# A change to a kernel

A Trainium2 kernel in raw Bass. Each change is traced through the code before it is run; then its result is given, and at the end why.

## The inputs

From the reference program:

~~~python
D_MODEL = 1024
BATCH = 1
SEQ = 512
DEPTH = 2
HEAD_DIM = 64
ATTN_W = D_MODEL // 2
N_Q_HEADS = ATTN_W // HEAD_DIM
N_KV_HEADS = N_Q_HEADS // 4
GQA_GROUP = N_Q_HEADS // N_KV_HEADS
KV_W = N_KV_HEADS * HEAD_DIM
CONV_W = D_MODEL // 4
CONV_HEADS = CONV_W // HEAD_DIM
CONV_K = 3
FFT_W = D_MODEL // 4
FFT_GROUP_DIM = 64
FFT_GROUPS = FFT_W // FFT_GROUP_DIM
MIX_W = ATTN_W + CONV_W + FFT_W
IN_SIZES = (ATTN_W, KV_W, KV_W, ATTN_W, CONV_W, CONV_W, CONV_W, CONV_W, FFT_W, FFT_W)
IN_W = sum(IN_SIZES)
GRID_W = 64
ROPE_THETA = 10000.0
ROPE_HALF = HEAD_DIM // 2
Q_BLOCK = 128
RMS_EPS = 1e-6
LN_EPS = 1e-5
DEEPNORM_ALPHA = (2 * DEPTH) ** 0.25
DEEPNORM_BETA = (8 * DEPTH) ** -0.25
ADA_SCALE = 0.1
N_EVEN = (DEPTH + 1) // 2
N_ODD = DEPTH // 2
D_FF = 2816
FFN_RES = 0.5
NORM_EPS = 1e-6
CHUNK = 64
CONV_W_2 = 4
GLA_HEADS = 4
GLA_DK = 64
GLA_DV = 128
GLA_LORA = 16
GLA_GATE_NORM = 16.0
GLA_QK = GLA_HEADS * GLA_DK
GLA_V = GLA_HEADS * GLA_DV
GDN_HEADS = 4
GDN_DK = 128
def setup_inputs(seed=0):
    out = dict(first_inputs(seed))
    for name, value in second_inputs(seed + 1).items():
        if name != "x":
            out[name + "_2"] = value
    return out
def setup_inputs(seed=0):
    import zlib
    import numpy as np
    out = dict(_drawn_inputs(seed))
    spreads = {}
    factors = {'b_ada': 4.133,
     'q_gain': 8.0,
     'k_gain': 8.0,
     'rwkv_a0_2': 3.509,
     'rwkv_k_k_2': 12.143,
     'rwkv_ln_w_2': 2.96,
     'rwkv_ln_b_2': 6.693,
     'lru_ba_2': 64.0,
     'lru_bx_2': 45.066,
     'lru_conv_b_2': 3.206}
    for name, (base, spread) in spreads.items():
        noise = np.random.default_rng([zlib.crc32(name.encode()), seed]).standard_normal(out[name].shape)
        drawn = base * np.exp(spread * noise) if base else spread * noise
        out[name] = __import__('jax').numpy.asarray(drawn.astype(out[name].dtype))
    for name, factor in factors.items():
        out[name] = (out[name] * factor).astype(out[name].dtype)
    return out
~~~

## The kernel

This version passes the check below. Parts that the changes do not touch are left out, as marked.

~~~python
from contextlib import ExitStack
import numpy as np
import concourse.bass as bass
from concourse import mybir
F32 = mybir.dt.float32
F32R = mybir.dt.float32r
ALU = mybir.AluOpType
ACT = mybir.ActivationFunctionType
AX_X = mybir.AxisListType.X
P = 128
D = 1024
T = 512
# ... lines 13 to 24 left out
LEAD = 3
# ... lines 26 to 28 left out
GA0, GC0, GF0, K0, Q0, V0, FU0, N_FIRST = 0, 4, 6, 8, 9, 13, 20, 22
CU, CC, CB = (14, 17), (15, 18), (16, 19)
ROPED = (K0, Q0, Q0 + 1, Q0 + 2, Q0 + 3)
# ... lines 32 to 39 left out
             **{U_DV + h: (8 + h, DV + h) for h in range(4)}}
U_SOLVE, U_STATE = 22, 25
GLR_ROW, DA_ROW, DB_ROW = 0, 32, 64
LX0, R0, RK0, RV0, WA0, GL0, N_ODD = 0, 0, 4, 8, 12, 13, 22
U_WA, U_K, U_V, U_GL, U_R, U_LY = 4, 5, 9, 13, 14, 18
SHIFTED = {U_WA: WA0, U_GL: GL0, **{U_K + j: RK0 + j for j in range(4)}, **{U_R + j: R0 + j for j in range(4)},
           **{U_V + j: RV0 + j for j in range(4)}}
STREAM = []
for _l in range(DEPTH):
    STREAM += [(f"first{_l}", N_FIRST, "k"), (f"firstout{_l}", KT, "k")]
for _i in range(DEPTH):
    for _j in range(2):
        for _q, _half in enumerate(HALVES):
            STREAM += [(f"ffn{_i}{_j}{_q}", 2 * _half, "k"), (f"down{_i}{_j}{_q}", 2 * KT, f"d{_q}")]
        if _j == 0:
            STREAM += [(f"mix{_i}", (N_EVEN, N_ODD)[_i % 2], "k"), (f"mixout{_i}", KT, "k")]
UNIT0, _n = {}, 0
for _name, _count, _kind in STREAM:
    UNIT0[_name] = _n
    _n += _count
N_UNITS = _n
IN_ARRAY, _m = {}, {"k": 0, "d0": 0, "d1": 0}
WIDTH = {"k": UNIT, "d0": HALVES[0] // 2 * P, "d1": HALVES[1] // 2 * P}
UNIT_WIDTH = []
for _name, _count, _kind in STREAM:
    IN_ARRAY[_name] = _m[_kind]
    _m[_kind] += _count
    UNIT_WIDTH += [WIDTH[_kind]] * _count
VECS = [("c", 8), ("bada", 48), ("qg", 2), ("kg", 2), ("cw", 12), ("lng", 16), ("lnb", 16),
        ("nw", 96), ("lorab", 2), ("glan", 1), ("gdnconv", 48), ("alog", 4), ("dtb", 4), ("gdnn", 1),
        ("mu", 14), ("w0", 4), ("a0", 4), ("kk", 4), ("ka", 4), ("rk", 4), ("lnw", 4), ("lnbb", 4),
        ("lconv", 16), ("lconvb", 4), ("lba", 4), ("lbx", 4), ("lam", 4),
        ("eps6", 1), ("eps6x4", 1), ("eps5", 1), ("epsg", 1), ("one", 1)]
VCOL, _n = {}, 0
for _name, _count in VECS:
    VCOL[_name] = _n
    _n += _count
# ... lines 77 to 83 stand in the diff
    _n += _count
NC = _n
SMALLS = [("fmix", 2 * 2 * P), ("lora", 2 * P), ("wa2", 4 * P), ("g2", 4 * P), ("lwa", 4 * P), ("lwx", 4 * P)]
SCOL, _n = {}, 0
for _name, _count in SMALLS:
    SCOL[_name] = _n
    _n += _count
NS = _n
def step_counter(name, sem, known, seen):
    count = [0]
    def signal(step=None):
        count[0] += 1
        if step is not None:
            assert (name, step) not in seen, step
            seen[name, step] = count[0]
        return sem, 1
    def so_far():
        return sem, count[0]
    def done(*step):
        return sem, known.get((name, step if len(step) > 1 else step[0]), 1)
    return signal, so_far, done
def write_program(nc, known, x_in, w_k, w_d0, w_d1, w_shift, w_ada, c_in, vec_in, cst_in, small_in, dft_in, out):
    with ExitStack() as ctx:
        def sb(name, shape, dt=F32):
            return ctx.enter_context(nc.sbuf_tensor(name, shape, dt))
        def sem(name):
            return ctx.enter_context(nc.semaphore(name))
        X = sb("residual", [P, KT, T])
        with nc.sbuf_tensor("work", [P, 48, T], F32) as BIG:
            pass
        HID = sb("hidden", [P, 24, T], F32R)
        sb("outputs", [P, 8, T])
        H = sb("normed", [P, 2 * KT, T], F32R)
        RING = sb("ring", [P, SLOTS, UNIT])
        WH = sb("weights_high", [P, SPLIT, UNIT], F32R)
        WL = sb("weights_low", [P, SPLIT, UNIT], F32R)
        CST = sb("constants", [P, NC])
        VEC = sb("vectors", [P, NV])
        SMALL = sb("small_weights", [P, NS])
        GATE = sb("silu_gate", [P, 4, T])
        RSTD = sb("rstd", [P, 2, T])
        MOD = sb("modulation", [P, 2, 24])
        SHIFT = sb("bias_offset", [P, 2 + KT])
        STAT = sb("softmax_stats", [P, 4, 32])
        LRUV = sb("lru_vectors", [P, 16])
        STATE = sb("state", [P, 4 * P])
        NORM = sb("norm_columns", [P, 12])
        PS = [ctx.enter_context(nc.psum_tensor(f"bank{i}", [P, T], F32)) for i in range(8)]
        w_loaded = [sem(f"w_loaded{i}") for i in range(SLOTS)]
        unit_high = sem("unit_high")
        unit_split = sem("unit_split")
        unit_used = sem("unit_used")
        vectors_in = sem("vectors_in")
        start_in = sem("start_in")
        x_loaded = [sem(f"x_loaded{i}") for i in range(4)]
        shift_in = [sem(f"shift_in{i}") for i in range(4)]
        c_copies_in = sem("c_copies_in")
        c_again_in = sem("c_again_in")
        scale_in = [sem(f"scale_in{u}") for u in range(KT)]
        ada_in = [sem(f"ada_in{i}") for i in range(8)]
# ... lines 144 to 149 stand in the diff
        act_signal, act_so_far, act_done = step_counter("act", sem("act_steps"), known, seen)
        dve_signal, dve_so_far, dve_done = step_counter("dve", sem("dve_steps"), known, seen)
        pool_signal, pool_so_far, pool_done = step_counter("pool", sem("pool_steps"), known, seen)
        def v(name, j=0):
            return VEC[:, VCOL[name] + j:VCOL[name] + j + 1]
        def cst(name, a=0, b=None):
            c, n = CCOL[name]
            return CST[:, c + a:c + (n if b is None else b)]
        def tile(i):
            return BIG[:, i, :]
        def by_tt(ap):
            return ap.rearrange("p (t c) -> p t c", t=TT)
        def by_chunk(ap):
            return ap.rearrange("p (n c) -> p n c", c=CH)
        def mask4(name):
            return cst(name).unsqueeze(1).broadcast_to([P, TT, P])
        def mask_chunks(name):
            return cst(name + "c").unsqueeze(1).broadcast_to([P, 4, CH])
        def compact(norm):
            return norm[0] in ("post", "pln") or norm == ("ln", 1) or norm[0] == "pre" and norm[1].startswith("mix")
        def col(tt, w=P):
            return slice(tt * w, tt * w + w)
        def loaded(u):
            return w_loaded[u % SLOTS], 16 * (u // SLOTS + 1)
        COUNT = {name: count for name, count, _ in STREAM}
        COPIED, n_copied = {}, 0
        for name, count, _ in STREAM:
            if name.startswith(("first", "mix")):
                COPIED[name] = n_copied
                n_copied += count
        def dense_bank(name, j):
            if name.startswith("firstout"):
                return PS[(1, 2, 3, 4, 5, 0)[j % 6]]
            if name == "mixout1":
                return PS[1 + j % 6]
            if name.startswith("first"):
# ... lines 186 to 193 left out
        def raw(j):
            return (cst("cos"), cst("sin"))[j % 2]
        def cumulated(j):
            return (tile(12), tile(23), tile(22), cst("sel"))[j]
        def gelu_input(i):
            return (raw(U_LY), raw(U_LY + 1), cst("sel"), tile(12))[i]
# ... lines 200 to 206 left out
        for q, half in enumerate(HALVES):
            FFN_GROUPS += [("pair", q, p, w) for p in range(half) for w in range(2)]
# ... lines 209 to 233 left out
        def ada_chunk(m):
            first = 0 if SCALE1 + 4 <= m < GATE1 else 24
            return BIG[:, first + 2 * (m % 4):first + 2 + 2 * (m % 4), :]
# ... lines 237 to 246 left out
        GSQ = [tile(25), tile(26), tile(27), cst("sel")]
        def gla_state(j, c):
            return tile(28 + 2 * j + (c - 1) // 4)[:, col((c - 1) % 4)]
        GC_ROWS, FADE = [cst("cos"), cst("sin")], [cst("sel"), STATE[:]]
        LOWER, SCORE, STATE_KEPT = [tile(28), tile(29)], [tile(30), tile(31)], tile(27)
        DXS, DXT = [tile(25), tile(26)], [cst("cos"), cst("sin")]
        DNT, DNXS = [tile(9), tile(10)], [cst("sel"), STATE[:]]
# ... lines 254 to 267 left out
        Z = [tile(40), tile(41), cst("sin"), cst("sel")]
# ... lines 269 to 327 left out
        def _(pool):
# ... lines 329 to 343 left out
            def dft_load(l):
                pool.wait_ge(tile_copied, COPIED[f"first{l}"] + N_FIRST)
# ... lines 346 to 362 left out
        def _(pe):
            def mm(o, lhsT, rhs, start=True, stop=True):
                return pe.matmul(o, lhsT, rhs, start=start, stop=stop, skip_group_check=True)
            def step(ins, *name):
                ins.then_inc(*pe_signal(name if len(name) > 1 else name[0]))
# ... lines 368 to 467 left out
                    step(ins, "meanspread", norm)
                    spread(norm)
                    stay_busy(PS[5], T, T // 2)
                else:
                    pe.wait_ge(*act_done("sq", norm, 6))
                    token_columns(PS[7], tile(6), True)
                    pe.wait_ge(*dve_done("qsum", norm))
                    token_columns(PS[7], tile(0), False)
                    pe.wait_ge(*dve_done("rsum", norm))
                    step(token_columns(PS[5], tile(17), True, True), "offset", norm)
                    step(mm(PS[6][:], cst("onesD"), tile(17)), "mean", norm)
                    pe.wait_ge(*act_done("sq", norm, KT - 1))
                    step(token_columns(PS[7], tile(7), False, True), "ms", norm)
                    spread(norm)
                    stay_busy(PS[5], *([T] * 4 if norm == ("pln", DEPTH - 1) else [T // 2]))
            def token_major(name, t0, n, bank):
                for t in range(n):
                    pe.wait_ge(tile_copied, COPIED[name] + t0 + t + 1)
                    for tt in range(TT):
                        ins = pe.transpose(PS[bank + t][:, col(tt)], tile(t0 + t)[:, col(tt)], cst("ident"))
                    step(ins, "turn", name, t)
            def first_block(l):
                name = f"first{l}"
                u0, c0 = UNIT0[name], COPIED[name]
                def part(j, a, b):
                    o, wh, wl = dense_bank(name, j)[:], WH[:, (u0 + j) % SPLIT, :], WL[:, (u0 + j) % SPLIT, :]
                    if a == 0:
                        pe.wait_ge(unit_split, u0 + j + 1)
                        if j >= FILLING + 2:
                            pe.wait_ge(tile_copied, c0 + j - 1)
                        elif FILLING > j >= 4:
                            pe.wait_ge(tile_copied, c0 + j - 3)
                    for k in range(a, b):
                        ins = product(o, wh[:, col(k)], wl[:, col(k)], H[:, k, :], H[:, KT + k, :], k == 0, k == KT - 1)
                    if b == KT:
                        ins.then_inc(unit_used, 1)
# ... lines 504 to 514 stand in the diff
                if l == 0:
                    pe.wait_ge(consts_in, 32)
                for j in range(K0 + 1, FILLING):
                    part(j, 0, 4)
                    if j - K0 - 1 < 5:
                        rms(j - K0 - 1)
# ... lines 521 to 528 stand in the diff
                        part(FILLING + at // KT, at % KT, at % KT + 1)
                def scores(p):
                    t, qt = p // 4, p % 4
                    pe.wait_ge(*dve_done("rope", l, t + 1))
                    if p == 0:
                        pe.wait_ge(*act_done("turn", name, 0))
                    if p >= 2:
                        pe.wait_ge(*act_done("exp", l, p - 2, 1))
                    if p >= 6 and p % 4 == 2:
                        pe.wait_ge(*dve_done("yattn", l, t - 1))
                    for s in range(2):
                        r = slice(64 * s, 64 * s + 64)
                        ins = mm(PS[2 * (p % 2) + s][:], tile(Q0 + t)[r, col(qt)], tile(K0)[r, :])
                    step(ins, "score", l, p)
                def turn(p, s):
                    pe.wait_ge(*dve_done("probs", l, p, s))
                    if p:
                        pe.wait_ge(*act_done("pT", l, p - 1, s))
                    else:
                        pe.wait_ge(tile_copied, c0 + FILLING)
                    for st in range(TT):
                        ins = pe.transpose(PS[4 + s][:, col(st)], probs(p, s)[:, col(st)], cst("ident"))
                    step(ins, "turned", l, p, s)
                def values(t):
                    pe.wait_ge(*act_done("pT", l, 4 * t + 3, 1))
                    if t < 3:
                        pe.wait_ge(*act_done("exp", l, 4 * t + 4, 0))
                    for st in range(TT):
                        for s in range(2):
                            ins = mm(PS[0][64 * s:64 * s + 64, :], tile(V0)[:, st * P + 64 * s:st * P + 64 * s + 64],
                                     tile(24 + 4 * s + st), start=(st == 0), stop=(st == TT - 1))
                    step(ins, "attn", l, t)
                def fourier_mix():
                    pe.wait_ge(tile_copied, c0 + FU0 + 1)
                    fm = SMALL[:, SCOL["fmix"] + l * 2 * P:SCOL["fmix"] + (l + 1) * 2 * P]
                    mm(PS[6][:, 0:2 * P], cst("c64"), fm)
                    step(mm(PS[6][:, 2 * P:4 * P], cst("s64"), fm), "fmix", l)
# ... lines 566 to 641 left out
            def ffn(f):
# ... lines 643 to 652 left out
                for q, half in enumerate(HALVES):
                    u0 = UNIT0[f"ffn{f}{q}"]
                    first = 0
                    if q == 0:
# ... lines 657 to 661 left out
                        first = LEAD
                    for j in range(first, 2 * half):
# ... lines 664 to 670 left out
                    u0, n = UNIT0[f"down{f}{q}"], half // 2
                    for t in range(KT - 2 if q == 1 else KT):
                        bank_free("down", q, t)
                        for part in range(2):
# ... lines 675 to 677 left out
                            for k in range(n):
# ... lines 679 to 681 left out
                                ins = product(o, wh[:, col(k)], wl[:, col(k)], HID[:, x, :], HID[:, 12 + x, :],
                                              x == 0, x == half - 1)
# ... lines 684 to 720 left out
            def last_tiles(f):
# ... lines 722 to 734 left out
                if f == LAST:
                    products(6, 0, 0)
                    step(products(6, 1, 0), "half", f, 6, 0)
                    products(7, 0, 0)
                    step(products(7, 1, 0), "half", f, 7, 0)
                    products(6, 0, 1)
                    mean_square(f, 0)
                    step(products(6, 1, 1), "half", f, 6, 1)
                    spread_half(f, 0)
                    products(7, 0, 1)
                    step(products(7, 1, 1), "half", f, 7, 1)
# ... lines 746 to 748 left out
                else:
                    products(6, 0, 0)
                    products(6, 0, 1).then_inc(unit_used, 1)
                    step(products(6, 1, 0), "half", f, 6, 0)
                    products(7, 0, 0)
                    step(products(7, 1, 0), "half", f, 7, 0)
# ... lines 755 to 759 left out
            def last_mix_tiles(f, banks_copied):
# ... lines 761 to 772 left out
                step(products(6, 0, 0, KT), "half", f, 6, 0)
                step(products(7, 0, 0, KT), "half", f, 7, 0)
# ... lines 775 to 779 left out
            def even_mixer():
# ... lines 781 to 799 left out
                def decay_inputs():
                    pe.wait_ge(*act_done("gate", 1))
                    pick = cst("ident", DA_ROW, DA_ROW + 64).rearrange("p (w x) -> p w x", w=2)[:, :, 0:4]
                    for tt in range(TT):
                        ins = mm(PS[7][:, 8 * tt:8 * tt + 8].rearrange("p (w h) -> p w h", w=2), tile(SM)[:, col(tt)], pick)
                    step(ins, "small")
                def decay_sums():
# ... lines 807 to 809 left out
                    mm(PS[7][:, 16:32], cst("blk1"), small(C_G))
                    for r in range(2):
                        ins = mm(PS[7][:, 32 + 16 * r:48 + 16 * r],
                                 cst("blk1", CH * r, CH * r + 1).broadcast_to([P, P]), small(C_G))
# ... lines 814 to 889 left out
                def decay_rows(g):
                    pe.wait_ge(*act_done("glasq", g))
                    pe.wait_ge(*dve_done("gcrows", g))
                    mm(PS[3 + g][:], cst("blk1"), GC_ROWS[g], stop=False)
# ... lines 894 to 1113 left out
            def odd_projection():
# ... lines 1115 to 1148 left out
                def key_squares():
                    pe.wait_ge(*act_done("rgate", 2))
                    for j in range(4):
                        pe.wait_ge(*act_done("kksq", j))
                        ins = mm(PS[6][32 * j:32 * j + 32, :], cst("blk1")[:, 32:96:2], tile(22 + j))
                    step(ins, "kk2")
                def key_roots(j):
# ... lines 1156 to 1158 left out
                    step(mm(PS[6 + j % 2][:], cst("pick")[:, col(j)], tile(22)), "kroot", j)
                def bonus(j):
                    pe.wait_ge(*dve_done("bonus0", j))
                    step(mm(PS[4 + j][:], cst("blk1"), GATE[:, j, :]), "bonus", j)
# ... lines 1163 to 1191 left out
            def rwkv():
# ... lines 1193 to 1311 left out
                def group_norm(tt, stage):
                    if stage == 0:
# ... lines 1314 to 1316 left out
                        step(mm(PS[0].rearrange("p (j c) -> p j c", j=4), cst("blk64"), BIG[:, 0:4, col(tt)]), "gmean", tt)
                    elif stage == 1:
                        pe.wait_ge(*act_done("gsq", tt))
                        for j in range(4):
                            ins = mm(PS[0][32 * j:32 * j + 32, 0:P], cst("blk64")[:, 32:96:2], tile(22)[:, col(j)])
                        step(ins, "gvar", tt)
                    elif stage == 2:
                        pe.wait_ge(*dve_done("grstd", tt))
                        for j in range(4):
                            ins = mm(PS[0][:, col(j)], cst("pick")[:, col(j)], tile(12)[:, 0:P])
# ... lines 1327 to 1356 left out
                for half in range(2):
                    a, b = 2 * half, 2 * half + 1
                    to_sum(a)
                    to_sum(b)
                    for level in range(1, LEVELS):
                        c = level - 1
                        together = half == 1 and c < 4
# ... lines 1364 to 1423 left out
        def _(act):
# ... lines 1425 to 1480 left out
            def junction(f):
# ... lines 1482 to 1484 left out
                def squared(t, h):
# ... lines 1486 to 1489 left out
                    else:
                        act.wait_ge(*pe_done("half", f, t, 0))
# ... lines 1492 to 1536 left out
                    if name.startswith("firstout"):
                        l = int(name[8])
                        if j == 4:
                            act.wait_ge(*pe_done("mean4", ("pln", l)))
                            a(tile(18), PS[6][:], ACT.Copy, "mean4", ("pln", l), scale=2.0, chain=False)
                            shifted_squares(0, l)
                            shifted_squares(1, l)
                        elif j == 5:
                            for k in (2, 3, 4):
                                shifted_squares(k, l)
                        elif j == 6:
                            shifted_squares(5, l)
                            shifted_squares(6, l)
                        elif j == 7:
                            root_table()
            def square_of_output(norm, k, source):
                if k == 0:
                    a(GATE[:, 2, :], source, ACT.Square, "osq", norm, 0, chain=False)
                else:
                    if k >= 3:
                        act.wait_ge(*dve_done("total", norm, k - 2))
                    a(GATE[:, k % 2, :], source, ACT.Square, "osq", norm, k, chain=False)
            def pre_norm(name, w, after):
                for k in range(KT):
                    act.wait_ge(*after(k))
                    a(H[:, k, :], X[:, k, :], ACT.Copy, "t", name, k, scale=v("nw", w * 8 + k), chain=False)
                    a(tile(k), X[:, k, :], ACT.Square, "sq", name, k, chain=False)
            def turned(name, t0, n, bank):
                for t in range(n):
                    act.wait_ge(*pe_done("turn", name, t))
                    a(tile(t0 + t), PS[bank + t][:], ACT.Copy, "turn", name, t, chain=False)
            def first_block(l):
                name = f"first{l}"
                u0, c0 = UNIT0[name], COPIED[name]
                def evict(j, func):
                    act.wait_ge(unit_used, u0 + j + 1)
                    if K0 <= j < V0:
# ... lines 1574 to 1583 stand in the diff
                        a(tile(17 + i), PS[6][:], ACT.Sqrt, "rsd", l, i, bias=v("eps6"), chain=False)
                    elif j == V0:
                        turned(name, V0, 1, 1)
                def turned_probs(p, s):
                    act.wait_ge(*pe_done("turned", l, p, s))
                    if p % 4 == 0 and p:
                        act.wait_ge(*pe_done("attn", l, p // 4 - 1))
                    a(BIG[:, 24 + 4 * s:28 + 4 * s, col(p % 4)], by_tt(PS[4 + s][:]), ACT.Copy, "pT", l, p, s, chain=False)
                def ft(tt):
                    act.wait_ge(*pe_done("ft", l, tt))
                    a(tile(TURNED_BY_FT[tt]), PS[6 + tt][:], ACT.Copy, "ft", l, tt, chain=False)
                def high_of_output(k):
                    act.wait_ge(*(dve_done("yattn", l, k) if k < 4 else dve_done("conv", l, k - 4) if k < 6 else
                                  dve_done("four", l, k - 6)))
                    a(H[:, k, :], tile(Y_FIRST[k]), ACT.Copy, "t", f"firstout{l}", k, chain=False)
                for p in range(PAIRS + 1):
                    if p % 2 == 0 and 2 <= p <= 12:
                        if p == 2:
                            act.wait_ge(*dve_done("rope", l, 4))
                        evict(FILLING + p // 2 - 1, ACT.Copy)
                    if p == 12:
                        act.wait_ge(*dve_done("conv", l, 1))
                        act.wait_ge(*pe_done("fmix", l))
                        a(GATE[:, 2, :], PS[6][:], ACT.Copy, "fmix", l, chain=False)
                    for s in range(2):
                        if p < PAIRS:
                            act.wait_ge(*dve_done("negmax", l, p, s))
                            if p >= 2:
                                act.wait_ge(*pe_done("turned", l, p - 2, s))
                            w = 2 * p + s
                            a(probs(p, s), PS[2 * (p % 2) + s][:], ACT.Exp, "exp", l, p, s, bias=STAT[:, 1, w:w + 1],
                              scale=0.125, accum=STAT[:, 2, w:w + 1], chain=False)
                    for s in range(2):
                        if p:
                            turned_probs(p - 1, s)
                        if p == 13:
                            ft(s)
# ... lines 1621 to 1627 left out
            def ffn(f):
                for q, half in enumerate(HALVES):
# ... lines 1630 to 1634 left out
                    for p in range(half):
# ... lines 1636 to 1928 left out
            def rwkv():
# ... lines 1930 to 1949 left out
                for half in range(2):
                    for level in range(1, LEVELS):
                        if half == 1 and level in (3, 5):
                            output(level // 2 - 1)
                        for tt in (2 * half, 2 * half + 1):
                            act.wait_ge(*(dve_done("xs", tt, level) if level < LEVELS - 1 else pe_done("xt", tt, level)))
                            a(XT[tt % 2], PS[2 * (tt % 2) + 1][:], ACT.Copy, "xt", tt, level, chain=False)
                    for tt in (2 * half, 2 * half + 1):
# ... lines 1958 to 2000 left out
            for l in range(DEPTH):
# ... lines 2002 to 2014 left out
                for k in range(KT):
                    act.wait_ge(*dve_done("t", f"first{l}", k))
                    a(H[:, k, :], tile(8 + k), ACT.Identity, "t", f"first{l}", k, bias=MOD[:, l, k:k + 1], chain=False)
# ... lines 2018 to 2022 left out
            for i in range(DEPTH):
                if i == 0:
                    pre_norm("00", 0, lambda k: dve_done("x", "first", 1, k))
# ... lines 2026 to 2040 left out
        def _(dve):
            ve = nc.vector
            def d(ins, *name, chain=True, pair=False):
                ins.then_inc(*dve_signal((name if len(name) > 1 else name[0]) if name else None))
                steps, value = dve_so_far()
                if pair:
                    dve.wait_ge(steps, value - 1)
                elif chain:
                    dve.wait_ge(steps, value)
# ... lines 2050 to 2076 left out
            def normed_input(l, after):
                for k in range(KT + 1):
                    if k < KT:
                        d(stt(tile(8 + k), tile(8 + k), MOD[:, l, 8 + k:9 + k], PS[7][:] if l else RSTD[:, 1, :], ALU.mult, ALU.mult),
                          "t", f"first{l}", k, chain=False)
                    if k:
                        dve.wait_ge(*act_done("t", f"first{l}", k - 1))
                        d(stt(H[:, KT + k - 1, :], tile(7 + k), MOD[:, l, k - 1:k], H[:, k - 1, :].bitcast(F32),
                              ALU.add, ALU.subtract), "h", f"first{l}", k - 1, chain=False)
# ... lines 2086 to 2152 left out
            def last_norm(l):
                for k in range(KT + 2):
# ... lines 2155 to 2158 left out
                    if 0 < k <= KT:
                        dve.wait_ge(*dve_done("xn", ("pln", l), k - 1))
                        d(ve.tensor_scalar(X[:, k - 1, :], X[:, k - 1, :], v("lnb", 8 * l + k - 1), None, ALU.add),
                          "x", "first", l, k - 1, chain=False)
# ... lines 2163 to 2200 left out
            def downed_half(f, t, h):
                if h and f != LAST:
                    dve.wait_ge(unit_used, last_used(f, t))
                else:
                    dve.wait_ge(*pe_done("half", f, t, h))
# ... lines 2206 to 2253 left out
                        reciprocal_half(f, 1)
                low_half(KT - 2, 0)
                low_half(KT - 1, 0)
                scaled(0, 1)
                scaled(1, 1)
                low(u + 3)
                for k in range(2, KT):
                    scaled(k, 1)
                    low_half(k - 2, 1)
                low_half(KT - 2, 1)
                low_half(KT - 1, 1)
            def ada(q, u):
                l, part = divmod(q, 3)
                m = (q - 2) * KT + u
                if q == 1:
                    dve.wait_ge(scale_in[u], 16)
                else:
                    dve.wait_ge(ada_signal(m), 16 * (1 if SCALE1 + 4 <= m < GATE1 else m // 4 + (m < GATE1)))
                w = scale_chunk(u) if q == 1 else ada_chunk((q - 2) * KT + u)
                d(ve.scalar_tensor_tensor(out=w, in0=w, scalar=v("one"), in1=BIG[:, 22:24, :], op0=ALU.mult, op1=ALU.mult,
                                          accum_out=MOD[:, l, 8 * part + u:8 * part + u + 1]), "ada", q - 1, u,
                  chain=(u == KT - 1))
                if u == KT - 1:
                    m = MOD[:, l, 8 * part:8 * part + 8]
                    d(stt(m, m, 1.0 if part else 0.0, VEC[:, VCOL["bada"] + 8 * q:VCOL["bada"] + 8 * q + 8], ALU.add, ALU.add),
                      chain=(q == 1))
            def shift():
                dve.wait_ge(*pe_done("mod", 1))
                d(ve.tensor_tensor(MOD[:, 0, 0:8], PS[7][:, 0:8], VEC[:, VCOL["bada"]:VCOL["bada"] + 8], ALU.add), "shift0",
                  chain=False)
            def first_block(l):
                name = f"first{l}"
                u0, c0 = UNIT0[name], COPIED[name]
                def normed(i):
                    dve.wait_ge(*act_done("rsd", l, i))
                    r, x = tile(17 + i), tile(ROPED[i])
# ... lines 2290 to 2298 stand in the diff
                    low(u0 + j + SPLIT)
                    if l == 0:
                        if j == K0 + 1:
                            dve.wait_ge(consts_in, 32)
                        for m in range(2 * j, 2 * j + 2) if j < KT else ():
                            ada(2 + m // KT, m % KT)
                    elif j < KT:
                        ada(2 + GATE1 // KT, j)
                    if K0 <= j < V0:
                        dve.wait_ge(tile_copied, c0 + j + 1)
                        normed(j - K0)
                    if 2 <= j - K0 < 7:
                        roped(j - K0 - 2)
                def largest(p, s):
                    w = 2 * p + s
                    d(ve.reduce_max(STAT[:, 0, w:w + 1], PS[2 * (p % 2) + s][:], AX_X))
                    d(ve.tensor_scalar(STAT[:, 1, w:w + 1], STAT[:, 0, w:w + 1], -0.125, None, ALU.mult),
                      "negmax", l, p, s, chain=False)
                def scaled_probs(p, s):
                    w = 2 * p + s
                    dve.wait_ge(*act_done("exp", l, p, s))
                    d(ve.reciprocal(STAT[:, 3, w:w + 1], STAT[:, 2, w:w + 1]))
                    d(ve.tensor_scalar(probs(p, s), probs(p, s), STAT[:, 3, w:w + 1], None, ALU.mult), "probs", l, p, s)
                def gated(t):
                    dve.wait_ge(*pe_done("attn", l, t))
                    d(ve.tensor_tensor(tile(Q0 + t), PS[0][:], tile(GA0 + t), ALU.mult), "yattn", l, t, chain=False)
                def conv(j, part):
                    u, y, w = GATE[:, 3, :], tile(CU[j]), 6 * l + j
                    if part == 0:
                        dve.wait_ge(tile_copied, c0 + CB[j] + 1)
                        d(ve.tensor_tensor(u, tile(CC[j]), tile(CU[j]), ALU.mult))
                        d(ve.tensor_scalar(y, u, v("cw", w + 2), None, ALU.mult))
                    elif part == 1:
                        d(stt(y[:, 1:T], u[:, 0:T - 1], v("cw", w), y[:, 1:T], ALU.mult, ALU.add))
                        d(stt(y[:, 0:T - 1], u[:, 1:T], v("cw", w + 4), y[:, 0:T - 1], ALU.mult, ALU.add))
                    else:
# ... lines 2335 to 2426 left out
            def ffn(f):
# ... lines 2428 to 2431 left out
                for q, half in enumerate(HALVES):
                    up, down = UNIT0[f"ffn{f}{q}"], UNIT0[f"down{f}{q}"]
                    for p in range(half):
# ... lines 2435 to 2859 left out
            def rwkv():
# ... lines 2861 to 2928 left out
                for half in range(2):
                    a, b = 2 * half, 2 * half + 1
                    start_inverse(a)
                    start_inverse(b)
                    for level in range(1, LEVELS):
                        c = level - 1
                        together = half == 1 and c < 4
# ... lines 2936 to 2994 left out
                for stage in range(4):
                    group_norm(3, stage)
            dve.wait_ge(vectors_in, 16)
            first_norm()
            bias_mean()
            low(LEAD)
            first_block(0)
            residual(0)
            following_norm(1)
            first_block(1)
            residual(1)
            last_norm(1)
            for i in range(DEPTH):
                pre_norm(f"{i}0", 6 * i, UNIT0[f"ffn{i}00"])
                ffn(f"{i}0")
                junction(f"{i}0")
                pre_norm(f"mix{i}", 6 * i + 2, UNIT0[f"mix{i}"])
                if i % 2 == 0:
                    even_mixer()
                else:
                    odd_projection()
                    rwkv()
                for k in range(KT - 2):
                    dve.wait_ge(tile_copied, COPIED[f"mixout{i}"] + k + 1)
                    total_of_output(f"mix{i}", k)
                    low(UNIT0[f"mixout{i}"] + k + SPLIT)
                junction(f"mix{i}")
                pre_norm(f"{i}1", 6 * i + 4, UNIT0[f"ffn{i}10"])
                ffn(f"{i}1")
                if i + 1 < DEPTH:
                    junction(f"{i}1")
                else:
                    last_output(LAST)
    return seen
def _units(w, k_tiles=KT):
    k, n = w.shape
# ... lines 3031 to 3036 stand in the diff
    heads, k_units, down0, down1 = _heads_order(), [], [], []
    for l in range(DEPTH):
# ... lines 3039 to 3045 stand in the diff
    def ffn(i, j):
        at = 0
        for half, down in zip(HALVES, (down0, down1)):
            f = slice(at * P, (at + half) * P)
            g, u = _units(a["ffn_w_gate_2"][i, j][:, f]), _units(a["ffn_w_up_2"][i, j][:, f])
            k_units.append(np.stack([g, u], 1).reshape(2 * half, P, UNIT))
            w = a["ffn_w_down_2"][i, j][f].reshape(2, half // 2, P, KT, P)
            down.append(w.transpose(3, 0, 2, 1, 4).reshape(2 * KT, P, half // 2 * P))
            at += half
    for i in range(DEPTH):
        ffn(i, 0)
        if i % 2 == 0:
            w = a["even_w_in_2"][i // 2]
            small = np.zeros((D, P), w.dtype)
            small[:, GLR_ROW:GLR_ROW + 16] = w[:, 1536:1552]
            small[:, DA_ROW:DA_ROW + 4] = w[:, 3600:3604]
            small[:, DB_ROW:DB_ROW + 4] = w[:, 3604:3608]
            k_units.append(_units(np.concatenate(
                [small, w[:, 256:512], w[:, :256], w[:, 512:1024], w[:, 2064:2576], w[:, 1552:2064], w[:, 2576:3088],
                 w[:, 3088:3600], w[:, 1024:1536]], 1)))
            k_units.append(_units(a["even_w_out_2"][i // 2]))
        else:
            w = a["odd_w_in_2"][i // 2]
            k_units.append(_units(np.concatenate(
                [w[:, 1792:2304], w[:, 1536:1664], w[:, 512:1024], w[:, 1024:1536], w[:, 1664:1792], w[:, :512],
                 w[:, 2304:2816]], 1)))
            w = a["odd_w_out_2"][i // 2]
            k_units.append(_units(np.concatenate([w[512:], w[:512]], 0)))
        ffn(i, 1)
    return np.concatenate(k_units), np.concatenate(down0), np.concatenate(down1)
def _vectors(a):
    dt = a["x"].dtype
    out = np.zeros((P, NV), dt)
    def put(name, x, rows=slice(None)):
# ... lines 3080 to 3087 stand in the diff
    put("nw", _columns(a["norm_w_2"]))
    put("lorab", _columns(a["gla_lora_b_2"]))
    put("glan", _columns(a["gla_norm_2"]))
    put("gdnconv", _columns(a["gdn_conv_2"]))
    put("alog", a["gdn_a_log_2"][0:1])
    put("dtb", a["gdn_dt_bias_2"][0:1])
    put("gdnn", _columns(a["gdn_norm_2"]))
    for name, key in (("mu", "rwkv_mu"), ("w0", "rwkv_w0"), ("a0", "rwkv_a0"), ("kk", "rwkv_k_k"), ("ka", "rwkv_k_a"),
                      ("rk", "rwkv_r_k"), ("lnw", "rwkv_ln_w"), ("lnbb", "rwkv_ln_b"), ("lconv", "lru_conv_w"),
                      ("lconvb", "lru_conv_b"), ("lba", "lru_ba"), ("lbx", "lru_bx"), ("lam", "lru_lambda")):
        put(name, _columns(a[key + "_2"]))
    for name, value in (("eps6", 1e-6), ("eps6x4", 4e-6), ("eps5", 1e-5), ("epsg", 64e-5), ("one", 1.0)):
        out[:, VCOL[name]] = value
    return out
def _small_weights(a):
    dt = a["x"].dtype
    out = np.zeros((P, NS), dt)
    for l in range(DEPTH):
        for g in range(4):
            j, s = g // 2, 64 * (g % 2)
            c = SCOL["fmix"] + l * 2 * P + j * P + s
            out[s:s + 64, c:c + 64] = a["f_mix"][l, g]
    out[0:16, SCOL["lora"]:SCOL["lora"] + 2 * P] = a["gla_lora_w2_2"][0]
    out[0:64, SCOL["wa2"]:SCOL["wa2"] + 4 * P] = a["rwkv_w2_2"][0]
    out[64:128, SCOL["wa2"]:SCOL["wa2"] + 4 * P] = a["rwkv_a2_2"][0]
    out[:, SCOL["g2"]:SCOL["g2"] + 4 * P] = a["rwkv_g2_2"][0]
    for b in range(8):
        j, s = b // 2, 64 * (b % 2)
        for name, key in (("lwa", "lru_wa_2"), ("lwx", "lru_wx_2")):
            c = SCOL[name] + j * P + s
            out[s:s + 64, c:c + 64] = a[key][0, b]
    return out
def _constants():
    f32 = np.float32
    out = np.zeros((P, NC), f32)
    def put(name, x):
        c, n = CCOL[name]
        out[:, c:c + n] = x
    half = 32
    inv_freq = (f32(1.0) / (f32(10000.0) ** (np.arange(0, half, 2, dtype=f32) / f32(half)))).astype(f32)
# ... lines 3128 to 3141 stand in the diff
    put("ident", np.eye(P))
    put("incl", same & (query >= key))
    put("strict", same & (query > key))
    blocks = {name: out[0:CH, CCOL[name][0]:CCOL[name][0] + CH] for name in ("ident", "incl", "strict")}
    for b in range(LEVELS):
        w = 1 << b
        level = (key // (2 * w) == query // (2 * w)) & (key // w % 2 == 0) & (query // w % 2 == 1)
        blocks[f"lev{b}"] = level[0:CH, 0:CH] if b == 0 else level[0:CH, 0:CH].T
    for name, block in blocks.items():
        put(name + "c", np.concatenate([block, block], 0))
    put("hidec", np.where(p[:, None] % CH > np.arange(CH)[None, :], -1e30, 0.0))
    put("onesD", 1.0 / D)
    put("ones128", 1.0 / P)
    put("ones1", 1.0)
    put("blk1", (key // 64 == query // 64))
    put("blk64", (key // 64 == query // 64) / 64.0)
    for h in range(4):
        c = CCOL["sel"][0] + h * P
        out[DA_ROW + h, c:c + P] = 1.0
        out[DB_ROW + h, c:c + P] = 1.0
    pick = np.zeros((P, 4, P), f32)
    for j in range(4):
        pick[32 * j, j, 0:64] = 1.0
        pick[32 * j + 16, j, 64:P] = 1.0
    put("pick", pick.reshape(P, 4 * P))
    d = np.arange(64)
    turn = 2 * np.pi * ((d[:, None] * d[None, :]) % 64) / 64
    for name, m in (("c64", np.cos(turn)), ("s64", np.sin(turn))):
        put(name, np.kron(np.eye(2), m))
    t = np.arange(T)
    turn = 2 * np.pi * ((t[:, None] * t[None, :]) % T) / T
    scale = 1.0 / np.sqrt(T * 64.0)
    dft = np.stack([np.cos(turn) * scale, -np.sin(turn) * scale])[:, 0:T // 2]
    dft[1, 0] = np.cos(turn[T // 2]) * scale
    dft = dft.reshape(2, 2, P, T).transpose(2, 0, 1, 3).reshape(P, 4, T)
    return out, dft.astype(f32)
def kernel(**inputs):
# ... lines 3179 to 3184 left out
    w_shift = a["w_ada"][0, :, 0:D].reshape(KT, P, 2, T).transpose(1, 2, 0, 3).reshape(P, 16, T)
    w_ada = np.stack([a["w_ada"][l, :, q * D:q * D + D].T.reshape(KT, P, 2, T).transpose(1, 0, 2, 3).reshape(P, 16, T)
                      for l in range(DEPTH) for q in range(3) if l or q])
    c_in = np.broadcast_to(a["c"].reshape(1, 2, T), (P, 2, T))
    constants, dft = _constants()
    x = a["x"][0].T.reshape(KT, P, T).transpose(1, 0, 2)
# ... lines 3191 to 3204 left out
    return y.transpose(1, 0, 2).reshape(D, T).T.reshape(1, T, D)
~~~

## The check

Each version is built for the chip and then run in the instruction-level simulator with its race detector on. The run must end, and the outputs must be finite and agree with the reference within bounds. A version can fail by a data race, a semaphore race, a deadlock, NaN or inf, wrong values, a read of memory that it has not written, or a refusal by the build. The simulator fills memory that was never written with NaN and refuses most reads of bytes that still belong to an earlier tile.

## Change 1, to the kernel above

~~~diff
--- before.py
+++ after.py
@@ -77,7 +77,7 @@
 NV = _n
 CSTS = [("ident", P), ("onesD", P), ("cos", T), ("sin", T), ("reset", T), ("incl", P), ("strict", P),
         *[(f"{m}c", CH) for m in ("ident", "incl", "strict", *[f"lev{b}" for b in range(LEVELS)])], ("hidec", CH), ("ones128", P), ("ones1", P),
-        ("blk1", P), ("blk64", P), ("perm", P), ("sel", 4 * P), ("c64", P), ("s64", P), ("pick", 4 * P)]
+        ("blk1", P), ("blk64", P), ("sel", 4 * P), ("c64", P), ("s64", P), ("pick", 4 * P)]
 CCOL, _n = {}, 0
 for _name, _count in CSTS:
     CCOL[_name] = (_n, _count)
@@ -144,6 +144,7 @@
         tile_copied = sem("tile_copied")
         consts_in = sem("consts_in")
         dft_in_s = sem("dft_in")
+        half_turned = [sem(f"half_turned{i}") for i in range(len(ROPED))]
         out_stored = sem("out_stored")
         seen = {}
         pe_signal, pe_so_far, pe_done = step_counter("pe", sem("pe_steps"), known, seen)
@@ -504,11 +505,6 @@
                 def rms(i):
                     pe.wait_ge(*act_done("rsq", l, i))
                     step(mm(PS[6][:], cst("blk64"), tile(17 + i)), "rms", l, i)
-                def rot(i):
-                    pe.wait_ge(*dve_done("rn", l, i))
-                    if i:
-                        pe.wait_ge(*dve_done("rotated", l, i - 1))
-                    step(mm(PS[7][:], cst("perm"), tile(ROPED[i])), "rot", l, i)
                 leading_units(u0, [dense_bank(name, j)[:] for j in range(LEAD)], name)
                 for j in range(LEAD, K0 + 1):
                     part(j, 0, KT)
@@ -521,8 +517,6 @@
                     if j == V0 + 1:
                         token_major(name, V0, 1, 1)
                     part(j, 4, KT)
-                    if j - K0 >= 3:
-                        rot(j - K0 - 3)
                 def fill(p, i):
                     at = 4 * p + i
                     if p < 12:
@@ -1574,10 +1568,16 @@
                         a(tile(17 + j - K0), dense_bank(name, j)[:], ACT.Square, "rsq", l, j - K0, chain=False)
                     nc.scalar.activation(tile(j), dense_bank(name, j)[:], func).then_inc(tile_copied, 1)
                     high(u0 + j + SPLIT)
+                def half_turn(i):
+                    act.wait_ge(*dve_done("rn", l, i))
+                    for b in range(0, P, 32):
+                        act.dma_start(tile(17 + i)[b:b + 32], tile(ROPED[i])[b ^ 32:(b ^ 32) + 32]).then_inc(half_turned[i], 16)
                 for j in range(K0):
                     evict(j, ACT.Silu)
                 for j in range(K0, FILLING):
                     evict(j, ACT.Copy)
+                    if j >= K0 + 2 and j - K0 - 2 < len(ROPED):
+                        half_turn(j - K0 - 2)
                     if j < V0:
                         i = j - K0
                         act.wait_ge(*pe_done("rms", l, i))
@@ -2290,9 +2290,9 @@
                     d(ve.reciprocal(r, r))
                     d(stt(x, x, v("qg" if i else "kg", l), r, ALU.mult, ALU.mult), "rn", l, i)
                 def roped(i):
-                    dve.wait_ge(*pe_done("rot", l, i))
+                    dve.wait_ge(half_turned[i], 64 * (l + 1))
                     r, x = tile(17 + i), tile(ROPED[i])
-                    d(ve.tensor_tensor(r, PS[7][:], cst("sin"), ALU.mult), "rotated", l, i, chain=False)
+                    d(ve.tensor_tensor(r, r, cst("sin"), ALU.mult), chain=False)
                     d(ve.tensor_tensor(x, x, cst("cos"), ALU.mult))
                     d(ve.tensor_tensor(x, x, r, ALU.add), "rope", l, i)
                 for j in range(FILLING):
@@ -3031,6 +3031,8 @@
     return w.reshape(k_tiles, P, n // P, P).transpose(2, 1, 0, 3).reshape(n // P, P, k_tiles * P)
 def _columns(a):
     return a.reshape(-1, P).T
+def _half_turn_order(n):
+    return np.arange(n).reshape(-1, 2, 2, 16).swapaxes(1, 2).reshape(n)
 def _heads_order():
     return np.concatenate([np.arange(h * 64, h * 64 + 64) for t in range(4) for h in (t, 4 + t)])
 def _weights(a):
@@ -3039,7 +3041,7 @@
         w = a["w_in"][l]
         cu, cb, cc, gc, fu, gf = (w[:, c:c + 256] for c in range(1280, 2816, 256))
         k_units.append(_units(np.concatenate(
-            [w[:, 768 + heads], gc, gf, w[:, 512:640], w[:, heads], w[:, 640:768],
+            [w[:, 768 + heads], gc, gf, w[:, 512 + _half_turn_order(P)], w[:, heads[_half_turn_order(512)]], w[:, 640:768],
              cu[:, :P], cc[:, :P], cb[:, :P], cu[:, P:], cc[:, P:], cb[:, P:], fu], 1)))
         w = a["w_out"][l]
         k_units.append(_units(np.concatenate([w[heads], w[512:]], 0)))
@@ -3080,8 +3082,8 @@
         out[rows, VCOL[name]:VCOL[name] + x.shape[1]] = x
     put("c", _columns(a["c"][0]))
     put("bada", np.concatenate([_columns(b) for b in a["b_ada"]], 1))
-    put("qg", np.concatenate([a["q_gain"], a["q_gain"]], 1).T)
-    put("kg", np.concatenate([a["k_gain"], a["k_gain"]], 1).T)
+    put("qg", np.concatenate([a["q_gain"], a["q_gain"]], 1).T[_half_turn_order(P)])
+    put("kg", np.concatenate([a["k_gain"], a["k_gain"]], 1).T[_half_turn_order(P)])
     put("cw", np.concatenate([_columns(w) for w in a["conv_w"]], 1))
     put("lng", np.concatenate([_columns(w) for w in a["ln_g"]], 1))
     put("lnb", np.concatenate([_columns(w) for w in a["ln_b"]], 1))
@@ -3128,14 +3130,9 @@
     row, column = np.arange(T) // 64, np.arange(T) % 64
     p = np.arange(P)
     position = np.where((p % 64 < half)[:, None], row, column).astype(f32)
-    angle = position * inv_freq[p % 16][:, None]
+    angle = (position * inv_freq[p % 16][:, None])[_half_turn_order(P)]
     put("cos", np.cos(angle))
-    put("sin", np.sin(angle))
-    perm = np.zeros((P, P), f32)
-    first = p % 32 < 16
-    perm[p[first] + 16, p[first]] = -1.0
-    perm[p[~first] - 16, p[~first]] = 1.0
-    put("perm", perm)
+    put("sin", np.sin(angle) * np.where(p % 64 < half, f32(-1.0), f32(1.0))[:, None])
     put("reset", (np.arange(T) % CH != 0).astype(f32))
     key, query = p[:, None], p[None, :]
     same = key // CH == query // CH
~~~

### Trace

1. Hunks in order.
   - `CSTS` drops `perm`, so CST shrinks by 128 columns.
   - `half_turned` adds 5 semaphores.
   - PE loses `rot(i)`: its PS[7] write and its waits on `rn` and `rotated`. The call for j - K0 >= 3 goes too.
   - ACT gains `half_turn(i)`: four DMAs from tile(ROPED[i]) to tile(17+i), called at j = 10..14.
   - DVE `roped` waits on `half_turned[i]` and multiplies r in place.
   - Host: `_half_turn_order` is applied to the K and Q weight columns, the gains, and the cos/sin rows. `sin` takes a sign.

2. Layout. `reshape(-1, 2, 2, 16).swapaxes(1, 2)` sends original 32a+16b+i to new position 32b+16a+i within each 64. The old partner was p±16, which flips b, and in the new order that is p^32. Old `perm[p+16, p] = -1` gave out[p] = -x[p+16] for first halves. The new sign is -1 where p % 64 < 32, which is b = 0. This agrees. The angle is built in original order and then its rows are permuted, with the sign applied afterwards by new position, so that agrees as well.

3. Do Q, K and gains carry the same order? K columns are 512 + order(128), Q columns are heads[order(512)], and gains are `.T[order(P)]` of shape (128, 2). All permute inside groups of 64, so the `blk64` mean square is unchanged and the score over rows 64s..64s+63 is a dot product over equally permuted terms. V and `w[heads]` of w_out are untouched, and neither depends on the order inside a Q/K head. The values hold.

4. DMA operands. b = 0, 32, 64, 96 reads 32, 0, 96, 64, each 32 partitions by 512 fp32. Source and destination are SBUF, there is no cast, and the issuing queue is ACT. The Trainium skill's page on DMA makes that HWDGE, legal for a plain copy. Partition is dim 0 on both sides. The four copies cover all 128 rows of tile(17+i), so no row of r stays the old reciprocal.

5. Do the DMAs race on r or x? `rn` is the DVE instruction that last reads r and writes x, and `act.wait_ge(*dve_done("rn", l, i))` stands before the copies. The PE read of tile(17+i) in `rms` precedes ACT's `rsd`, which precedes `rn`. After the copies, `dve.wait_ge(half_turned[i], 64 * (l + 1))` stands before r is read and x is overwritten by cos. Both directions are ordered.

6. Semaphore values. Each i gets 4 × 16 = 64 in layer 0 and 128 after layer 1. The same page warns that partial counts on a shared semaphore prove nothing. Here the wait is for the full total of all four. Could layer 1 increments meet the layer 0 wait? They are issued after `rn` of l = 1, which DVE reaches only after its l = 0 wait. No other increment can satisfy it.

7. DVE chaining. `d(r*sin, chain=False)` signals, then x*cos signals and waits for the current count, which includes the r product. The final add therefore reads both complete. An unnamed `d` passes None to the counter, which is allowed.

8. Deadlock by hand, with K0 = 8, V0 = 13. The fill runs p < 12 with four products each, 48/8 = 6 units, so FILLING = 16.
   - ACT j = 10: evict(10), half_turn(0) needs rn(0), made by DVE at j = 8 from rsd(0) of ACT j = 8.
   - ACT j = 12: half_turn(2) needs rn(2). DVE j = 10 runs `normed(2)` before `roped(0)`, and rsd(2) is ACT j = 10, already past.
   - ACT j = 14: half_turn(4) needs rn(4) at DVE j = 12. DVE passed roped(1) at j = 11, whose copies ACT issued at j = 11. rsd(4) is ACT j = 12.
   - DVE j = 14: roped(4) needs copies from ACT j = 14. ACT's `turned` at j = 13 needs PE's j = 14 step, whose visible inputs are earlier splits and copies.

   Every dependence points backwards; no cycle appears.

9. Tiles 17..21 are later filled by units 17..21. Is r still live? `if p == 2: act.wait_ge(*dve_done("rope", l, 4))` precedes evict(16), so all r reads and copies are finished before tile(17) is rewritten.

10. Removed PE waits. `rot(4)` made PE see rn(4), hence ACT's read of PS[6] in rsd(4). The lines defining the fill banks are left out; if unit 16 goes into PS[6], what now orders it? At PE j = 14, `token_major(name, V0, 1, 1)` waits for tile_copied c0+14, the copy of evict(13). ACT issues that after rsd(4), at j = 12, and the Trainium skill's TensorE page calls ScalarE's queue strict FIFO. So the PS[6] read is behind that count before any fill starts. Closed without the removed wait.

11. PS[7]. Its rot writes and `rotated` reads disappear together. The older layer 1 reader is `normed_input`, where DVE makes "t" from PS[7]. ACT's H then waits for "t", and H's low part follows, before the dense products need them. The layer 0 `shift0` read feeds MOD, used for the same H. Later PS[7] writers come after those products on PE. The scores still wait `rope` t+1, so Q and K are final: p = 0 waits rope(1), which follows rope(0).

12. Any remaining use of `perm`, `rot` or `rotated` would have to sit in left-out lines; none is printed. The split of the constants load is also left out. CST only shrinks, and offsets come from CCOL.

13. Weighing. The riskiest new access is the DMA overwrite of tile(17+i) while r and x are in use. It is closed before by the `rn` wait and after by the `half_turned` wait at 64(l+1). The lost PS[6] ordering is covered by the tile_copied wait in token_major. The permutation and sign agree. The forecast is a pass.

Verdict before the run: it passes the check (chance of passing: 88 in 100).

### Result

The version passed the check.

## Why change 1 passed

A near version failed with a semaphore race:

~~~text
SemaphoreRace: DVE (I-19626) waits for semaphore $138 half_turned >= 64, which can be met by Activation (I-16103) (incremented it to 16), Activation (I-16104) (incremented it to 32), Activation (I-16105) (incremented it to 48), Activation (I-16106) (incremented it to 64) and also by Activation (I-16116) (incremented it to 80), Activation (I-16117) (incremented it to 96), Activation (I-16118) (incremented it to 112), Activation (I-16119) (incremented it to 128): on hardware the wait may pass after either.
~~~

From that version to this one:

~~~diff
--- before.py
+++ after.py
@@ -145,5 +145,5 @@
         consts_in = sem("consts_in")
         dft_in_s = sem("dft_in")
-        half_turned = sem("half_turned")
+        half_turned = [sem(f"half_turned{i}") for i in range(len(ROPED))]
         out_stored = sem("out_stored")
         seen = {}
@@ -1572,5 +1572,5 @@
                     act.wait_ge(*dve_done("rn", l, i))
                     for b in range(0, P, 32):
-                        act.dma_start(tile(17 + i)[b:b + 32], tile(ROPED[i])[b ^ 32:(b ^ 32) + 32]).then_inc(half_turned, 16)
+                        act.dma_start(tile(17 + i)[b:b + 32], tile(ROPED[i])[b ^ 32:(b ^ 32) + 32]).then_inc(half_turned[i], 16)
                 for j in range(K0):
                     evict(j, ACT.Silu)
@@ -2291,5 +2291,5 @@
                     d(stt(x, x, v("qg" if i else "kg", l), r, ALU.mult, ALU.mult), "rn", l, i)
                 def roped(i):
-                    dve.wait_ge(half_turned, 64 * (len(ROPED) * l + i + 1))
+                    dve.wait_ge(half_turned[i], 64 * (l + 1))
                     r, x = tile(17 + i), tile(ROPED[i])
                     d(ve.tensor_tensor(r, r, cst("sin"), ALU.mult), chain=False)
~~~

The easiest place to break is the count that releases `roped`. In the near version all copies incremented one `half_turned`. ACT issues `half_turn(0)` at j = 10 and `half_turn(1)` at j = 11. The second waits only for `rn` 1, which DVE makes at j = 9, before `roped(0)`. Eight copies could therefore be in flight while DVE waited for 64. The message lists I-16103 to I-16106 reaching 64 and I-16116 to I-16119 reaching 128. These are likely the copies for i = 0 and i = 1.

The Trainium skill's DMA page gives the deciding rule: engines finish independently, so increments from a later DMA can fill an earlier count on a shared semaphore.

Here `then_inc(half_turned[i], 16)` gives each i its own semaphore, and `dve.wait_ge(half_turned[i], 64 * (l + 1))` needs all four copies of that i: 64, then 128. Layer 1 cannot help to meet the layer 0 wait, because its copies wait for `dve_done("rn", l, i)` and DVE makes that `rn` only after the layer 0 `roped(i)`. The same `rn` wait orders DVE's last read of r and write of x before the copies, and the full count orders the copies before both are overwritten.

The trace in hindsight. The forecast was right. Step 6 decided it: four increments of 16 per i and layer, a wait for the whole total, and layer 1 increments held behind `rn`. Step 5 closed the data side and step 10 the removed PE wait on `rn`. Step 8 rested partly on left-out lines: the value of `SPLIT` and the bodies of `low` and `high`. Steps 10 and 11 rested on the left-out fill banks and `leading_units`. Step 12 rested on unprinted uses of `perm`. The pass settles for the simulator that no deadlock, bank race or missing name arises there; a chip run is not run.

To carry over. When engine work is replaced by DMAs issued for several items in turn, check whether the next item's copies can be in flight before the previous item's wait passes and before the previous item's copies have all completed. If they can, and each item is to be waited for separately from the next, each item needs its own semaphore and a wait for the full total of its copies, with reuse of the semaphore ordered behind that wait or behind the increments it counts.
